# A change to a kernel

A Trainium2 kernel in raw Bass for eight cores. Each change is traced through the code before it is run; then its result is given, and at the end why.

## The inputs

From the reference program:

~~~python
D_MODEL = 1024
BATCH = 8
SEQ = 2048
DEPTH = 2
N_MIXERS = 2
SB_HEADS = 16
SB_HEAD_DIM = D_MODEL // SB_HEADS
Q_BLOCK = 128
D_RNN = (D_MODEL * 5) // 4
LRU_BLOCKS = 10
LRU_BLOCK_W = D_RNN // LRU_BLOCKS
CONV_W = 4
LRU_C = 8.0
D_FF = ((8 * D_MODEL // 3 + 127) // 128) * 128
N_SUB = 3
MACARON_W = 0.5
EPS = 1e-6
N_SB_LAYERS = (DEPTH + 1) // 2
N_LRU_LAYERS = DEPTH // 2
def setup_inputs(seed: int = 0) -> dict:
    key = jax.random.key(seed)
    ks = jax.random.split(key, 24)
    D = D_MODEL
    f32 = jnp.float32
    nrm = lambda k, shape, s: jax.random.normal(k, shape, f32) * s
    x = nrm(ks[0], (BATCH, SEQ, D), 1.0)
    c = nrm(ks[1], (BATCH, D), 1.0)
    mod_w = nrm(ks[2], (DEPTH, D, N_SUB * 3 * D), 0.2 * D ** -0.5)
    mod_b = nrm(ks[3], (DEPTH, N_SUB * 3 * D), 0.05)
    norm_g = 1.0 + nrm(ks[4], (DEPTH, N_SUB, D), 0.02)
    ffn_w_gu = nrm(ks[5], (DEPTH, 2, D, 2 * D_FF), D ** -0.5)
    ffn_w_down = nrm(ks[6], (DEPTH, 2, D_FF, D), D_FF ** -0.5)
    sb_w_qkv = nrm(ks[7], (N_SB_LAYERS, D, 3 * D), D ** -0.5)
    sb_w_o = nrm(ks[8], (N_SB_LAYERS, D, D), D ** -0.5)
    lru_w_in = nrm(ks[9], (N_LRU_LAYERS, D, 2 * D_RNN), D ** -0.5)
    lru_conv_w = nrm(ks[10], (N_LRU_LAYERS, CONV_W, D_RNN), CONV_W ** -0.5)
    lru_conv_b = nrm(ks[11], (N_LRU_LAYERS, D_RNN), 0.02)
    lru_w_r = nrm(ks[12], (N_LRU_LAYERS, LRU_BLOCKS, LRU_BLOCK_W, LRU_BLOCK_W), LRU_BLOCK_W ** -0.5)
    lru_b_r = nrm(ks[13], (N_LRU_LAYERS, D_RNN), 0.1)
    lru_w_i = nrm(ks[14], (N_LRU_LAYERS, LRU_BLOCKS, LRU_BLOCK_W, LRU_BLOCK_W), LRU_BLOCK_W ** -0.5)
    lru_b_i = nrm(ks[15], (N_LRU_LAYERS, D_RNN), 0.1)
    a_c = jax.random.uniform(ks[16], (N_LRU_LAYERS, D_RNN), f32, 0.9, 0.999)
    a0 = a_c ** (1.0 / LRU_C)
    lru_lambda = jnp.log(a0) - jnp.log1p(-a0)
    lru_w_out = nrm(ks[17], (N_LRU_LAYERS, D_RNN, D), D_RNN ** -0.5)
    final_norm_g = 1.0 + nrm(ks[18], (D,), 0.02)
    return {"x": x, "c": c, "mod_w": mod_w, "mod_b": mod_b, "norm_g": norm_g,
            "ffn_w_gu": ffn_w_gu, "ffn_w_down": ffn_w_down,
            "sb_w_qkv": sb_w_qkv, "sb_w_o": sb_w_o,
            "lru_w_in": lru_w_in, "lru_conv_w": lru_conv_w, "lru_conv_b": lru_conv_b,
            "lru_w_r": lru_w_r, "lru_b_r": lru_b_r, "lru_w_i": lru_w_i, "lru_b_i": lru_b_i,
            "lru_lambda": lru_lambda, "lru_w_out": lru_w_out, "final_norm_g": final_norm_g}
~~~

## The kernel

This version passes the check below. Parts that the changes do not touch are left out, as marked.

~~~python
import contextlib
import numpy as np
import concourse.bass as bass
import concourse.mybir as mybir
from concourse.bass_utils import run_bass_kernel_spmd
F32 = mybir.dt.float32
BF16 = mybir.dt.bfloat16
AF = mybir.ActivationFunctionType
ALU = mybir.AluOpType
EPS = 1e-6
LRU_C = 8.0
S, D, DFF, DRNN, DEPTH = 2048, 1024, 2816, 1280, 2
KD, NT, NB, KF, KR = D // 128, S // 512, S // 128, DFF // 128, DRNN // 128
NU = 18
GROUPS = ((0, 8), (8, 8), (16, 6))
NSLOT, SLOT = 3, 4096
TH = S // 2
O_C = 0
O_MODB = KD
O_G = O_MODB + DEPTH * 9 * KD
O_FG = O_G + DEPTH * 3 * KD
O_CW = O_FG + KD
O_CB = O_CW + KR * 4
O_BR = O_CB + KR
O_BI = O_BR + KR
O_LAM = O_BI + KR
NSM = O_LAM + KR
NCONST = 4 * 128
class Sig:
    def __init__(self, nc, name, known):
        self.sem = nc.alloc_semaphore(name=name)
        self.name = name
        self.n = 0
        self.at = {}
        self.known = known
    def mark(self, key, step=1):
        self.n += step
        self.at[key] = self.n
        return step
    def value(self, key):
        if self.known is None:
            return 1
        return self.known[self.name][key]
class Line:
    def __init__(self, h):
        self.h = h
        self.seen = {}
    def wait_ge(self, sig, key):
        v = sig.value(key)
        if v > self.seen.get(sig.name, 0):
            self.seen[sig.name] = v
            self.h.wait_ge(sig.sem, v)
def host_consts():
    j = np.arange(128)[:, None]
    s = np.arange(128)[None, :]
    ones = np.ones((128, 128), np.float32)
    negUI = -(j >= s).astype(np.float32)
    negLs = -(j < s).astype(np.float32)
    tri = (j < s).astype(np.float32)
    return np.ascontiguousarray(np.concatenate([ones, negUI, negLs, tri], axis=1))
def colmajor(v):
    v = np.asarray(v, np.float32).reshape(-1, 128)
    return np.ascontiguousarray(v.T)
def host_smalls(b, inputs):
    sm = np.zeros((128, NSM), np.float32)
    sm[:, O_C:O_C + KD] = colmajor(inputs["c"][b])
    for l in range(DEPTH):
        sm[:, O_MODB + l * 9 * KD: O_MODB + (l + 1) * 9 * KD] = colmajor(inputs["mod_b"][l])
        sm[:, O_G + l * 3 * KD: O_G + (l + 1) * 3 * KD] = colmajor(inputs["norm_g"][l].reshape(-1))
    sm[:, O_FG:O_FG + KD] = colmajor(inputs["final_norm_g"])
    cw = np.asarray(inputs["lru_conv_w"][0], np.float32)
    sm[:, O_CW:O_CW + KR * 4] = cw.T.reshape(KR, 128, 4).transpose(1, 0, 2).reshape(128, KR * 4)
    for o, nm in ((O_CB, "lru_conv_b"), (O_BR, "lru_b_r"), (O_BI, "lru_b_i"), (O_LAM, "lru_lambda")):
        sm[:, o:o + KR] = colmajor(inputs[nm][0])
    return sm
def downs(g):
    return [(0, 512), (512, 512)] if g == len(GROUPS) - 1 else [(o, 256) for o in range(0, D, 256)]
def mod_pumps():
    at = {("norm", 0, 0): [(0, u) for u in range(4)]}
    todo = [(0, u) for u in range(4, NU)]
    for g, (g0, gn) in enumerate(GROUPS):
        for pu in range(gn // 2):
            at["pu", 0, 0, g, pu] = [todo.pop(0)] if todo else []
        for du in range(len(downs(g))):
            at["du", 0, 0, g, du] = [todo.pop(0)] if todo and g < 2 else []
    assert not todo
    return at
PUMPS = mod_pumps()
LRU_ITS = [(half, ug) for half in range(2) for ug in range(KR // 2)]
NEXT = {(0, 0): (0, 1), (0, 1): (0, 2), (0, 2): (1, 0), (1, 0): (1, 1), (1, 1): (1, 2), (1, 2): (2, 0)}
LO_PARTS = (range(0, 6), range(6, KR))
LO_AT = {3: (0, 0, 0), 4: (0, 0, 1), 5: (0, 1, 0), 6: (0, 1, 1), 8: (1, 0, 0), 9: (1, 0, 1)}
def lo_groups(og):
    return [(o, t) for o in range(4 * og, 4 * og + 4) for t in range(2)]
def keyblocks(qc):
    return list(range(4 * qc + 3, -1, -1))
def first_col(qc, kb):
    return max(0, 128 * (kb - 4 * qc))
STEPS = [(hg, hp, qc, kb) for hg in range(4) for hp in range(2) for qc in range(NT) for kb in keyblocks(qc)]
FIRST = {}
for _i, (_hg, _hp, _qc, _kb) in enumerate(STEPS):
    FIRST.setdefault((_hg, _hp, _qc), _i)
LAST = {(hg, hp, qc): FIRST[hg, hp, qc] + 4 * qc + 3 for hg, hp, qc in FIRST}
def side_jobs():
    jobs = []
    mods = [(1, u) for u in range(NU)]
    def qk(hg, hp, t):
        for kind in ("q", "k"):
            jobs.append(((kind, hg, hp, t), ("qk", hg, hp), 2, 4, FIRST[hg, 0, 0] if hp else FIRST.get((hg - 1, 1, 0), -1),
                         FIRST[hg, hp, t] - 4))
    def v(hg, tb):
        jobs.append((("v", hg, tb), ("v", hg), 1, 4, FIRST[hg - 1, 0, 0] + 2 if hg else -1, FIRST[hg, 0, tb // 4] + 1 - tb % 4))
    def wo(hg, t, first, due):
        for o in range(KD):
            jobs.append((("wo", hg, o, t), ("wo", hg), 1, 2, first, due))
    def mod(n):
        for _ in range(n):
            l, u = mods.pop(0)
            jobs.append((("mod", l, u), ("mod", l, u), 2, 3, 0, len(STEPS) - 2))
# ... lines 120 to 138 left out
def side_plan(jobs):
# ... lines 140 to 144 left out
    for i in range(-1, len(STEPS)):
# ... lines 146 to 148 left out
        while todo and (late >= 0 or (credit >= todo[0][3] and todo[0][4] <= i)):
            n, p, parts, cost, first, due = todo.pop(0)
            assert first <= i
            at[i].append((n, p, p == parts - 1))
            credit = max(credit - cost, -6)
            late -= 1
    assert not todo
    return at
JOBS = side_jobs()
SIDE = side_plan(JOBS)
JOB_NO = {job[0]: n for n, job in enumerate(JOBS)}
JOB_OUT = {"q": "qkv_set", "k": "qkv_set", "v": "qkv_set", "wo": "x_set", "mod": "mod_add"}
def weight_units(T):
    gu = [T["ffn_w_gu"][l, f].rearrange("(k p) c -> p k c", p=128) for l in range(2) for f in range(2)]
    qkv = T["sb_w_qkv"][0].rearrange("(k p) c -> p k c", p=128)
    win = T["lru_w_in"][0].rearrange("(k p) c -> p k c", p=128)
    units = []
    def mods(place):
        for l, u in PUMPS.get(place, []):
            src = T["mod_w"][l].rearrange("(k p) c -> p k c", p=128)[:, :, u * 512:(u + 1) * 512]
            units.append((("mod", l, u), [(src, 0, KD, 512)], "mod_mm", (l, u)))
    def ffn(l, f):
        for g, (g0, gn) in enumerate(GROUPS):
            for pu in range(gn // 2):
                c0 = (g0 + 2 * pu) * 128
                wgu = gu[l * 2 + f]
                units.append((("gu", l, f, g, pu),
                              [(wgu[:, :, c0:c0 + 256], 0, KD, 256),
                               (wgu[:, :, DFF + c0:DFF + c0 + 256], KD * 256, KD, 256)],
                              "up_mm", (l, f, g0 + 2 * pu + 1, NT - 1)))
                mods(("pu", l, f, g, pu))
            wd = T["ffn_w_down"][l, f][g0 * 128:(g0 + gn) * 128, :].rearrange("(k p) c -> p k c", p=128)
            for du, (c0, cn) in enumerate(downs(g)):
                units.append((("down", l, f, g, du), [(wd[:, :, c0:c0 + cn], 0, gn, cn)],
                              "down_mm", (l, f, g, (c0 + cn) // 128 - 1, NT - 1)))
                mods(("du", l, f, g, du))
    mods(("norm", 0, 0))
    ffn(0, 0)
    for job, unit, parts, cost, first, due in JOBS:
        if units[-1][0] == unit or units[-2][0] == unit:
            continue
        if unit[0] == "qk":
            c0 = (2 * unit[1] + unit[2]) * 128
            units.append((unit, [(qkv[:, :, c0:c0 + 128], 0, KD, 128), (qkv[:, :, D + c0:D + c0 + 128], KD * 128, KD, 128)],
                          "side_mm", ("k", unit[1], unit[2], NT - 1)))
        elif unit[0] == "v":
            c0 = 2 * D + unit[1] * 256
            units.append((unit, [(qkv[:, :, c0:c0 + 256], 0, KD, 256)], "side_mm", ("v", unit[1], NB - 1)))
        elif unit[0] == "wo":
            wo = T["sb_w_o"][0][unit[1] * 256:unit[1] * 256 + 256, :].rearrange("(k p) c -> p k c", p=128)
            units.append((unit, [(wo, 0, 2, D)], "side_mm" if unit[1] < 3 else "wo_mm", ("wo", unit[1], KD - 1, NT - 1)))
        else:
            src = T["mod_w"][unit[1]].rearrange("(k p) c -> p k c", p=128)[:, :, unit[2] * 512:(unit[2] + 1) * 512]
# ... lines 202 to 206 left out
    def lo(half, part, og):
        ks = LO_PARTS[part]
        src = T["lru_w_out"][0][ks[0] * 128:(ks[-1] + 1) * 128, og * 512:og * 512 + 512].rearrange("(k p) c -> p k c", p=128)
        units.append((("lo", half, part, og), [(src, 0, len(ks), 512)], "lo_mm", (half, part, 4 * og + 3, 1)))
    def win_unit(kind, i, c0):
        units.append(((kind, i), [(win[:, :, c0:c0 + 256], 0, KD, 256)], kind + "_mm", (i, 1)))
    win_unit("xb", 0, DRNN)
# ... lines 214 to 224 left out
SIGS = ("consts_in", "cbf_in", "x_in0", "x_in1", "x_in2", "x_in3", "w_in0", "w_in1", "w_in2", "out0", "out1",
# ... lines 226 to 234 left out
def build_once(known):
    nc = bass.Bass("TRN2", target_bir_lowering=False)
    T = {}
    for name, shape in (("x", [D, S]), ("smalls", [128, NSM]), ("consts", [128, NCONST]),
# ... lines 239 to 242 left out
        T[name] = nc.dram_tensor(name, shape, F32, kind="ExternalInput").ap()
    out_ap = nc.dram_tensor("out", [D, S], F32, kind="ExternalOutput").ap()
    sig = {n: Sig(nc, n, known) for n in SIGS}
    def sb(name, shape, dt):
        return nc.alloc_sbuf_tensor(name, list(shape), dt)
    xT = sb("xT", [128, KD, S], F32)
    hT = sb("hT", [128, KD, S], BF16)
# ... lines 250 to 267 left out
    pairs = [nc.alloc_psum_tensor(f"bank{i}", [128, 2, 512], F32) for i in range(4)]
    banks = [pairs[i // 2][:, i % 2, :] for i in range(8)]
    def scratch(*tiles):
        with contextlib.ExitStack() as stack:
            return [stack.enter_context(nc.sbuf_tensor(n, list(shape), dt)) for n, shape, dt in tiles]
    actT, sg0, sg1, onT0, onT1 = scratch(
        ("actT", [128, 8, S], BF16), ("sg0", [128, 512], F32), ("sg1", [128, 512], F32),
        ("onT0", [128, KD, 512], F32), ("onT1", [128, KD, 512], F32))
    onT = [onT0, onT1]
    sgs = [sg0, sg1]
# ... lines 278 to 289 left out
    units = weight_units(T)
    slot_of = {u[0]: i % NSLOT for i, u in enumerate(units)}
    def wview(unit, off, a, b):
        return wslots[slot_of[unit]][:, off:off + a * b].rearrange("p (a b) -> p a b", a=a)
    def cols(t):
        return slice(t * 512, (t + 1) * 512)
    def x_final(l, sub, t):
        return {(0, 0): ("x", t), (0, 1): ("f", 0, 0, 2, KD - 1, t), (0, 2): ("wo", 3, KD - 1, t),
                (1, 0): ("f", 0, 1, 2, KD - 1, t), (1, 1): ("f", 1, 0, 2, KD - 1, t),
                (1, 2): ("lo", t // 2, 1, KD - 1, t % 2), (2, 0): ("f", 1, 1, 2, KD - 1, t)}[l, sub]
    PHASES = ((0, 0), (0, 1), (0, 2), (1, 0), (1, 1), (1, 2))
    def tensor_engine(h):
        q = Line(h)
        def mm(out, lhsT, rhs, first, final, skip=False):
            return h.matmul(out, lhsT=lhsT, rhs=rhs, start=first, stop=final, skip_group_check=skip)
        def wait_unit(unit):
            q.wait_ge(sig[f"w_in{slot_of[unit]}"], unit)
        def mod_unit(l, u, b, before):
            wait_unit(("mod", l, u))
            if before is not None:
                q.wait_ge(*before)
            wv = wview(("mod", l, u), 0, KD, 512)
            for fl in range(4):
                for k in range(KD):
                    ins = mm(banks[b][:, fl:fl + 1], wv[:, k, fl * 128:(fl + 1) * 128], cact[:, k:k + 1], k == 0, k == KD - 1)
            ins.then_inc(sig["mod_mm"].sem, sig["mod_mm"].mark((l, u)))
        def pump(place, b, before):
            for l, u in PUMPS.get(place, []):
                mod_unit(l, u, b, before)
                before = (sig["mod_add"], (l, u))
        def norm_sum(l, sub, t):
            q.wait_ge(sig["sq_set"], (l, sub, t))
            if t > 0:
                q.wait_ge(sig["inv_set"], (l, sub, t - 1))
            for k in range(KD):
                ins = mm(banks[7][:], ones_bf, sq[:, k, :], k == 0, k == KD - 1)
            ins.then_inc(sig["norm_mm"].sem, sig["norm_mm"].mark((l, sub, t)))
        def first_norm():
            q.wait_ge(sig["cbf_in"], 0)
            norm_sum(0, 0, 0)
            q.wait_ge(sig["cact_set"], 0)
            pump(("norm", 0, 0), 6, None)
            for t in range(1, NT):
                norm_sum(0, 0, t)
        def ffn(l, f):
            sub = 2 * f
            nl, nsub = NEXT[l, sub]
            n = 0
            nd = 0
            pumped = (sig["mod_add"], (0, 3))
            for g, (g0, gn) in enumerate(GROUPS):
                for pu in range(gn // 2):
                    unit = ("gu", l, f, g, pu)
                    wait_unit(unit)
                    wg, wu = wview(unit, 0, KD, 256), wview(unit, KD * 256, KD, 256)
                    for cc in range(2):
                        fa = g0 + 2 * pu + cc
                        for t in range(NT):
                            r = n % 2
                            q.wait_ge(sig["h_set"], (l, sub, t))
                            if n >= 2:
                                q.wait_ge(sig["silu_set"], (l, f, n - 2))
                            for k in range(KD):
                                ins = mm(banks[r][:], wg[:, k, cc * 128:(cc + 1) * 128], hT[:, k, cols(t)], k == 0, k == KD - 1)
                            ins.then_inc(sig["gate_up_mm"].sem, sig["gate_up_mm"].mark((l, f, fa, t)))
                            if n >= 2:
                                q.wait_ge(sig["act_set"], (l, f, n - 2))
                            for k in range(KD):
                                ins = mm(banks[2 + r][:], wu[:, k, cc * 128:(cc + 1) * 128], hT[:, k, cols(t)], k == 0, k == KD - 1)
                            ins.then_inc(sig["up_mm"].sem, sig["up_mm"].mark((l, f, fa, t)))
                            n += 1
                    pump(("pu", l, f, g, pu), 6, pumped)
                    if PUMPS.get(("pu", l, f, g, pu)):
                        pumped = (sig["mod_add"], PUMPS["pu", l, f, g, pu][-1])
                for du, (c0, cn) in enumerate(downs(g)[:4 if g < 2 else 0]):
                    unit = ("down", l, f, g, du)
                    wait_unit(unit)
                    for o in (2 * du, 2 * du + 1):
                        for t in range(NT):
                            down(l, f, g, unit, c0, cn, o, t, nd)
                            nd += 1
                    pump(("du", l, f, g, du), 6, pumped)
                    if PUMPS.get(("du", l, f, g, du)):
                        pumped = (sig["mod_add"], PUMPS["du", l, f, g, du][-1])
            for t in range(NT):
                for o in range(KD):
                    du = o // 4
                    unit = ("down", l, f, 2, du)
                    wait_unit(unit)
                    down(l, f, 2, unit, *downs(2)[du], o, t, nd)
                    nd += 1
                    if o == 3 and t > 0:
                        norm_sum(nl, nsub, t - 1)
            norm_sum(nl, nsub, NT - 1)
        def down(l, f, g, unit, c0, cn, o, t, nd):
            g0, gn = GROUPS[g]
            wd = wview(unit, 0, gn, cn)
            if nd >= 2:
                q.wait_ge(sig["x_set"], ("n", l, f, nd - 2))
            q.wait_ge(sig["act_set"], (l, f, (g0 + gn - 1) * NT + t))
            for k in range(gn):
                ins = mm(banks[4 + nd % 2][:], wd[:, k, o * 128 - c0:(o + 1) * 128 - c0], actT[:, k, cols(t)], k == 0, k == gn - 1)
            ins.then_inc(sig["down_mm"].sem, sig["down_mm"].mark((l, f, g, o, t)))
        def side(i):
            for n, p, done in SIDE[i]:
                job, unit, parts = JOBS[n][:3]
                kind = job[0]
                bank = banks[4 + n % 3]
                if p == 0:
                    wait_unit(unit)
                    if n >= 3:
                        before = JOBS[n - 3][0]
                        q.wait_ge(sig[JOB_OUT[before[0]]], before[1:] if before[0] == "mod" else before)
                if kind in ("q", "k"):
                    hg, hp, t = job[1:]
                    q.wait_ge(sig["h_set"], (0, 1, t))
                    wqk = wview(unit, 0 if kind == "q" else KD * 128, KD, 128)
                    for k in range(4 * p, 4 * p + 4):
                        ins = mm(bank, wqk[:, k, :], hT[:, k, cols(t)], k == 0, k == KD - 1)
                elif kind == "v":
                    hg, tb = job[1:]
                    q.wait_ge(sig["h_set"], (0, 1, tb // 4))
                    wv = wview(unit, 0, KD, 256)
                    for k in range(KD):
# ... lines 414 to 425 left out
                if done and kind == "mod":
                    ins.then_inc(sig["mod_mm"].sem, sig["mod_mm"].mark(job[1:]))
                elif done:
                    ins.then_inc(sig["side_mm"].sem, sig["side_mm"].mark(job))
        def attention():
            def z_mm(i):
# ... lines 432 to 437 left out
                for s in range(2):
                    pr = slice(64 * s, 64 * s + 64)
                    ins = mm(banks[s][:, c:512], kT[pr, hp, kb * 128:(kb + 1) * 128],
                             qT[pr, hp, qc * 512 + c:qc * 512 + 512], True, True)
                ins.then_inc(sig["z_mm"].sem, sig["z_mm"].mark(i))
            def r_mm(i, m, part):
                hg, hp, qc, kb = STEPS[i]
                c = first_col(qc, kb)
                for s in range(2):
                    ins = mm(banks[2 + s][:, c:512], m, sp_sb[i % 2][:, s, c:512], False, True, skip=True)
                ins.then_inc(sig["r_mm"].sem, sig["r_mm"].mark((i, part)))
            def r_zero():
                for s in range(2):
                    mm(banks[2 + s], zeros_bf[:, :], hT[:, 0, 0:512], True, True)
            def o_mm(i):
# ... lines 453 to 462 left out
                for s in range(2):
                    ins = mm(banks[7][64 * s:64 * s + 64, c:512], vv[hg % 2][:, kb, hp * 128 + s * 64:hp * 128 + s * 64 + 64],
                             w_sb[i % 2][:, s, c:512], False, True, skip=True)
                ins.then_inc(sig["o_mm"].sem, sig["o_mm"].mark(i))
            last = len(STEPS) - 1
            q.wait_ge(sig["zeros_set"], 0)
# ... lines 469 to 490 left out
            for o in range(KD):
                if o >= 4:
                    q.wait_ge(sig["x_set"], ("wo", 3, o - 4, NT - 1))
                for k in range(2):
                    ins = mm(banks[o % 4], wo[:, k, o * 128:(o + 1) * 128], oT[:, k, cols(NT - 1)], k == 0, k == 1)
                ins.then_inc(sig["wo_mm"].sem, sig["wo_mm"].mark(("wo", 3, o, NT - 1)))
            for t in range(NT):
                norm_sum(0, 2, t)
        def lru():
            last = len(LRU_ITS) - 1
            def xbranch(i, c, ts):
# ... lines 502 to 506 left out
                for t in ts:
                    q.wait_ge(sig["h_set"], (1, 1, 2 * half + t))
                    for k in range(KD):
                        ins = mm(banks[t], wx[:, k, c * 128:(c + 1) * 128], hT[:, k, cols(2 * half + t)], k == 0, k == KD - 1)
                if ts[-1] == 1:
                    ins.then_inc(sig["xb_mm"].sem, sig["xb_mm"].mark((i, c)))
            def gates_ri(i, c, t):
                n_ = 2 * LRU_ITS[i][1] + c
                q.wait_ge(sig["xcb_set"], (i, c))
                for j in range(2):
# ... lines 517 to 526 left out
                    ins = mm(banks[6 + j], wri[:, w0:w0 + 128], xcb[c][:, cols(t)], True, True)
                    ins.then_inc(sig["ri_mm"].sem, sig["ri_mm"].mark((i, c, t, j)))
            def gate(i, c):
                half, ug = LRU_ITS[i]
# ... lines 531 to 534 left out
                for t in range(2):
                    q.wait_ge(sig["h_set"], (1, 1, 2 * half + t))
                    for k in range(KD):
                        ins = mm(banks[2 + 2 * c + t], wga[:, k, c * 128:(c + 1) * 128], hT[:, k, cols(2 * half + t)], k == 0, k == KD - 1)
                ins.then_inc(sig["gate_mm"].sem, sig["gate_mm"].mark((i, c)))
            def out_group(half, part, o, t, bank):
                unit = ("lo", half, part, o // 4)
# ... lines 542 to 545 left out
                for n, k in enumerate(ks):
                    ins = mm(bank, wo[:, n, o % 4 * 128:o % 4 * 128 + 128], yT[:, k, cols(t)], n == 0, n == len(ks) - 1)
                ins.then_inc(sig["lo_mm"].sem, sig["lo_mm"].mark((half, part, o, t)))
            def out_proj(i, which):
                half, part, og = LO_AT[i]
# ... lines 551 to 601 left out
    def scalar_engine(h):
        q = Line(h)
        def act(out, in_, func, name, key, **kw):
            h.activation(out=out, in_=in_, func=func, **kw).then_inc(sig[name].sem, sig[name].mark(key))
        def square(l, sub, t):
            final = x_final(l, sub, t)
            if final[0] == "x":
                q.wait_ge(sig[f"x_in{t}"], t)
            else:
                q.wait_ge(sig["x_set"], final)
            if t > 0:
                q.wait_ge(sig["norm_mm"], (l, sub, t - 1))
            act(sq[:], xT[:, :, cols(t)], AF.Square, "sq_set", (l, sub, t))
        def shifted(l, sub, t, ks):
            q.wait_ge(sig["mod_fin"], (l, sub))
            for k in ks:
                q.wait_ge(sig["ntmp_set"], (l, sub, t, k))
                c = sub * 3 * KD + k
                act(hT[:, k, cols(t)], ntmp[k % 2][:], AF.Identity, "h_set", (l, sub, t) if k == KD - 1 else (l, sub, t, k),
                    bias=modv[l][:, c:c + 1], scale=1.0)
        def inv_root(l, sub, t):
            q.wait_ge(sig["norm_mm"], (l, sub, t))
            act(banks[7][:], banks[7][:], AF.Ln, "log_set", (l, sub, t), bias=float(D * EPS), scale=1.0)
            q.wait_ge(sig["log_set"], (l, sub, t))
            if t >= 2:
                q.wait_ge(sig["ntmp_set" if l < 2 else "on_set"], (l, sub, t - 2, KD - 1) if l < 2 else (t - 2, KD - 1))
            act(inv[t % 2][:], banks[7][:], AF.Exp, "inv_set", (l, sub, t), scale=-0.5)
        def norm(l, sub, ts):
            for t in ts:
                if t > ts[0]:
                    inv_root(l, sub, t - 1)
                    if l < 2:
                        shifted(l, sub, t - 1, range(0, 4))
                square(l, sub, t)
                if t > ts[0] and l < 2:
                    shifted(l, sub, t - 1, range(4, KD))
            inv_root(l, sub, ts[-1])
            if l < 2:
                shifted(l, sub, ts[-1], range(KD))
        def ffn(l, f):
            for n in range(KF * NT):
                q.wait_ge(sig["gate_up_mm"], (l, f, n // NT, n % NT))
                if n >= 2:
                    q.wait_ge(sig["act_set"], (l, f, n - 2))
                act(sgs[n % 2][:], banks[n % 2][:], AF.Silu, "silu_set", (l, f, n))
            norm(*NEXT[l, 2 * f], range(NT))
        def attention():
            def e_op(i):
                c = first_col(*STEPS[i][2:])
                q.wait_ge(sig["z_mm"], i)
                if i >= 3:
                    q.wait_ge(sig["w_set"], i - 3)
                act(e_sb[i % 3][:, :, c:512], pairs[0][:, :, c:512], AF.Exp, "e_set", i, scale=0.125)
            def sp_op(i):
                qc, kb = STEPS[i][2:]
                c = first_col(qc, kb)
                if kb >= 4 * qc:
                    q.wait_ge(sig["tri_set"], i)
                else:
                    q.wait_ge(sig["e_set"], i)
                if i >= 2:
                    q.wait_ge(sig["r_mm"], (i - 2, "local" if i - 2 == LAST[STEPS[i - 2][:3]] else "rest"))
                act(sp_sb[i % 2][:, :, c:512], e_sb[i % 3][:, :, c:512], AF.Ln, "sp_set", i, bias=1.0, scale=1.0)
            def E_op(i):
                c = first_col(*STEPS[i][2:])
                q.wait_ge(sig["r_mm"], (i, "local"))
                if i >= 2:
                    q.wait_ge(sig["w_set"], i - 2)
                act(E_sb[i % 2][:, :, c:512], pairs[1][:, :, c:512], AF.Exp, "E_set", i)
            e_op(0)
            sp_op(0)
            for i in range(len(STEPS)):
                if i + 1 < len(STEPS):
                    e_op(i + 1)
                E_op(i)
                if i + 1 < len(STEPS):
                    sp_op(i + 1)
            norm(0, 2, range(NT))
        def lru():
            last = len(LRU_ITS) - 1
            def xbranch(i, c):
                half, ug = LRU_ITS[i]
                q.wait_ge(sig["xb_mm"], (i, c))
                if half == 0:
                    act(halo[:, 2 * ug + c, :], banks[1][:, 508:512], AF.Copy, "halo_set", (i, c))
                if i > 0:
                    q.wait_ge(sig["conv_set"], (i - 1, c, 3))
                act(xbp[c][:, 4:4 + TH].rearrange("p (a b) -> p a b", a=2), pairs[0][:, :, :], AF.Copy, "xb_set", (i, c))
            def cast(i, c):
                q.wait_ge(sig["conv_set"], (i, c, 3))
                if i > 0:
                    q.wait_ge(sig["ri_mm"], (i - 1, c, 1, 1))
                act(xcb[c][:, :], xc[c][:, :], AF.Copy, "xcb_set", (i, c))
# ... lines 695 to 702 left out
            def decay(i, c):
                n_ = 2 * LRU_ITS[i][1] + c
                q.wait_ge(sig["r_set"], (i, c, 1))
                act(ra[c][:, :], ra[c][:, :], AF.Exp, "a_set", (i, c), scale=lruc[:, n_:n_ + 1])
            def beta(i, c):
                q.wait_ge(sig["aa_set"], (i, c))
                act(bt[c], bt[c], AF.Sqrt, "beta_set", (i, c), bias=1.0, scale=-1.0)
            def gelu_gate(i, c):
                q.wait_ge(sig["gate_mm"], (i, c))
                if i > 0:
                    q.wait_ge(sig["y_set"], (i - 1, c))
                else:
                    q.wait_ge(sig["norm_mm"], (1, 1, NT - 1))
                act(gg[c].rearrange("p (a b) -> p a b", a=2), pairs[1 + c][:, :, :], AF.Gelu_apprx_tanh, "gelu_set", (i, c))
# ... lines 717 to 730 left out
                    cast(i + 1, 1)
                    gates_ri(i + 1, 0, 0)
                    gates_ri(i + 1, 0, 1)
                    gates_ri(i + 1, 1, 0)
                    if i + 2 <= last:
                        xbranch(i + 2, 1)
                    gates_ri(i + 1, 1, 1)
                    decay(i + 1, 0)
                    decay(i + 1, 1)
                    beta(i + 1, 0)
                    beta(i + 1, 1)
            q.wait_ge(sig["y_set"], (last, 1))
            norm(1, 2, range(NT))
        q.wait_ge(sig["consts_in"], 0)
        act(cact[:], sm[:, O_C:O_C + KD], AF.Silu, "cact_set", 0)
        norm(0, 0, range(NT))
        ffn(0, 0)
        attention()
        ffn(0, 1)
        ffn(1, 0)
        lru()
        ffn(1, 1)
    def vector_engine(h):
        q = Line(h)
        def done(ins, name, key):
            ins.then_inc(sig[name].sem, sig[name].mark(key))
        def mod_add(l, u, b):
            q.wait_ge(sig["mod_mm"], (l, u))
            ob = O_MODB + l * 9 * KD + u * 4
            done(h.tensor_tensor(out=modv[l][:, u * 4:(u + 1) * 4], in0=banks[b][:, 0:4], in1=sm[:, ob:ob + 4], op=ALU.add),
                 "mod_add", (l, u))
        def pump(place):
            for l, u in PUMPS.get(place, []):
                mod_add(l, u, 6)
        def mod_scale(l, sub):
            og = O_G + l * 3 * KD + sub * KD
            A = Asc[l][:, sub * KD:(sub + 1) * KD]
            q.wait_ge(sig["mod_add"], (l, 6 * sub + 3))
            done(h.scalar_tensor_tensor(out=A, in0=modv[l][:, (sub * 3 + 1) * KD:(sub * 3 + 2) * KD], scalar=1.0,
                                        in1=sm[:, og:og + KD], op0=ALU.add, op1=ALU.mult), "mod_fin", (l, sub, 0))
            q.wait_ge(sig["mod_fin"], (l, sub, 0))
            done(h.tensor_scalar(out=A, in0=A, scalar1=float(np.sqrt(D)), scalar2=None, op0=ALU.mult), "mod_fin", (l, sub))
        def mod_gate(l, sub):
            q.wait_ge(sig["mod_add"], (l, 6 * sub + 5))
            done(h.tensor_scalar(out=gsc[l][:, sub * KD:(sub + 1) * KD], in0=modv[l][:, (sub * 3 + 2) * KD:(sub * 3 + 3) * KD],
                                 scalar1=1.0, scalar2=1.0 if sub == 1 else 0.5, op0=ALU.add, op1=ALU.mult),
                 "mod_fin", (l, sub, "gate"))
            q.wait_ge(sig["mod_fin"], (l, sub, "gate"))
        def scaled(l, sub, t, k):
            final = x_final(l, sub, t)
            if final[0] == "x":
                q.wait_ge(sig[f"x_in{t}"], t)
            else:
                q.wait_ge(sig["x_set"], (*final[:-2], k, final[-1]))
            q.wait_ge(sig["inv_set"], (l, sub, t))
            if l == 2:
                q.wait_ge(sig["on_set"], "gain")
                if t >= 2:
                    q.wait_ge(sig[f"out{t % 2}"], t - 2)
                done(h.scalar_tensor_tensor(out=onT[t % 2][:, k, :], in0=xT[:, k, cols(t)], scalar=fgs[:, k:k + 1],
                                            in1=inv[t % 2][:], op0=ALU.mult, op1=ALU.mult), "on_set", (t, k))
                return
            q.wait_ge(sig["mod_fin"], (l, sub))
            n = t * KD + k - 2
            if n >= 0:
                q.wait_ge(sig["h_set"], (l, sub, n // KD) if n % KD == KD - 1 else (l, sub, n // KD, n % KD))
            done(h.scalar_tensor_tensor(out=ntmp[k % 2][:], in0=xT[:, k, cols(t)],
                                        scalar=Asc[l][:, sub * KD + k:sub * KD + k + 1], in1=inv[t % 2][:],
                                        op0=ALU.mult, op1=ALU.mult), "ntmp_set", (l, sub, t, k))
        def finish(l, sub, ts, update):
# ... lines 801 to 803 left out
            for t in ts:
                for o in range(KD):
                    update(o, t)
                    if o < 4 and t > ts[0] + 1:
                        scaled(l, sub, t - 2, 4 + o)
                    elif o >= 4 and t > ts[0]:
                        scaled(l, sub, t - 1, o - 4)
            for k in range(4, KD):
                scaled(l, sub, ts[-1] - 1, k)
            for k in range(KD):
                scaled(l, sub, ts[-1], k)
        def first_norm():
            done(h.memset(zeros_bf[:], 0.0), "zeros_set", 0)
            q.wait_ge(sig["consts_in"], 0)
            done(h.tensor_scalar(out=fgs[:, :], in0=sm[:, O_FG:O_FG + KD], scalar1=float(np.sqrt(D)), scalar2=None, op0=ALU.mult),
                 "on_set", "gain")
            pump(("norm", 0, 0))
            mod_scale(0, 0)
            for t in range(NT):
                for k in range(KD):
                    scaled(0, 0, t, k)
        def resid(l, sub, b, o, t, *keys):
            done(h.scalar_tensor_tensor(out=xT[:, o, cols(t)], in0=banks[b][:], scalar=gsc[l][:, sub * KD + o:sub * KD + o + 1],
                                        in1=xT[:, o, cols(t)], op0=ALU.mult, op1=ALU.add), "x_set", keys[0])
            for key in keys[1:]:
                sig["x_set"].at[key] = sig["x_set"].n
        def ffn(l, f):
            nd = 0
            for g, (g0, gn) in enumerate(GROUPS):
                for pu in range(gn // 2):
                    for cc in range(2):
                        fa = g0 + 2 * pu + cc
                        for t in range(NT):
                            n = fa * NT + t
                            q.wait_ge(sig["up_mm"], (l, f, fa, t))
                            q.wait_ge(sig["silu_set"], (l, f, n))
                            if g > 0:
                                q.wait_ge(sig["down_mm"], (l, f, g - 1, KD - 1, t))
                            done(h.tensor_tensor(out=actT[:, fa - g0, cols(t)], in0=banks[2 + n % 2][:], in1=sgs[n % 2][:], op=ALU.mult),
                                 "act_set", (l, f, n))
                    pump(("pu", l, f, g, pu))
                if (l, f, g) == (0, 0, 0):
                    mod_gate(0, 0)
                if g == 2:
                    break
                for o in range(KD):
                    for t in range(NT):
                        down_update(l, f, g, o, t, nd)
                        nd += 1
                    if o % 2:
                        pump(("du", l, f, g, o // 2))
            finish(*NEXT[l, 2 * f], range(NT), lambda o, t: down_update(l, f, 2, o, t, nd + t * KD + o))
        def down_update(l, f, g, o, t, nd):
            q.wait_ge(sig["down_mm"], (l, f, g, o, t))
            if g > 0:
                q.wait_ge(sig["x_set"], ("f", l, f, g - 1, o, t))
            resid(l, 2 * f, 4 + nd % 2, o, t, ("f", l, f, g, o, t), ("n", l, f, nd))
# ... lines 861 to 883 left out
        def attention():
            def tri_op(i):
                qc, kb = STEPS[i][2:]
                c = first_col(qc, kb)
                if kb >= 4 * qc:
                    q.wait_ge(sig["e_set"], i)
                    done(h.tensor_tensor(out=e_sb[i % 3][:, :, c:c + 128], in0=e_sb[i % 3][:, :, c:c + 128], in1=tri[:, :].unsqueeze(1).broadcast_to([128, 2, 128]), op=ALU.mult),
                         "tri_set", i)
            def w_op(i):
                qc, kb = STEPS[i][2:]
                c = first_col(qc, kb)
                q.wait_ge(sig["E_set"], i)
                if kb >= 4 * qc:
                    q.wait_ge(sig["tri_set"], i)
                if i >= 2:
                    q.wait_ge(sig["o_mm"], i - 2)
                done(h.tensor_tensor(out=w_sb[i % 2][:, :, c:512], in0=e_sb[i % 3][:, :, c:512], in1=E_sb[i % 2][:, :, c:512], op=ALU.mult),
                     "w_set", i)
            def o_out(i):
                hg, hp, qc, kb = STEPS[i]
                q.wait_ge(sig["o_mm"], i)
                if hg > 0:
                    q.wait_ge(sig["side_mm"], ("wo", hg - 1, KD - 1, qc))
                done(h.tensor_copy(out=oT[:, hp, cols(qc)], in_=banks[7]), "o_set", (hg, hp, qc))
            side(-1)
            tri_op(0)
            for i in range(len(STEPS)):
                crowded = len(SIDE[i - 1]) > 3
                if i > 0 and crowded:
                    side(i - 1)
                if i + 1 < len(STEPS):
                    tri_op(i + 1)
                if i > 0 and i - 1 == LAST[STEPS[i - 1][:3]]:
                    o_out(i - 1)
                if i > 0 and not crowded:
                    side(i - 1)
                w_op(i)
            side(len(STEPS) - 1)
            o_out(len(STEPS) - 1)
            for o in range(KD):
                q.wait_ge(sig["wo_mm"], ("wo", 3, o, NT - 1))
                q.wait_ge(sig["x_set"], ("wo", 2, o, NT - 1))
                resid(0, 1, o % 4, o, NT - 1, ("wo", 3, o, NT - 1))
            mod_scale(0, 2)
            mod_gate(0, 2)
            for t in range(NT):
                for k in range(KD):
                    scaled(0, 2, t, k)
        def lru():
            last = len(LRU_ITS) - 1
            def head(i, c):
                half, ug = LRU_ITS[i]
                if half == 1:
                    q.wait_ge(sig["halo_set"], (i - 5, c))
                    q.wait_ge(sig["conv_set"], (i - 1, c, 3))
                    done(h.tensor_copy(out=xbp[c][:, 0:4], in_=halo[:, 2 * ug + c, :]), "head_set", (i, c))
# ... lines 940 to 979 left out
            def update(half, part, o, t, b):
                q.wait_ge(sig["lo_mm"], (half, part, o, t))
                if part:
                    q.wait_ge(sig["x_set"], ("lo", half, 0, o, t))
                resid(1, 1, b, o, 2 * half + t, ("lo", half, part, o, t))
            def updates(i, which):
                half, part, og = LO_AT[i]
                for g in which:
                    update(half, part, *lo_groups(og)[g], 6 + g % 2)
# ... lines 989 to 1027 left out
    def gpsimd_engine(h):
        q = Line(h)
        h.dma_start(out=cbf[:], in_=T["consts"][:, 0:384]).then_inc(sig["cbf_in"].sem, sig["cbf_in"].mark(0, 16))
        state = {"next": 0}
        def load_to(n):
            while state["next"] < min(n, len(units)):
                i = state["next"]
                name, pieces = units[i][:2]
                if i >= NSLOT:
                    q.wait_ge(sig[units[i - NSLOT][2]], units[i - NSLOT][3])
                s_in = sig[f"w_in{i % NSLOT}"]
                for src, off, a, b in pieces:
                    dst = wslots[i % NSLOT][:, off:off + a * b].rearrange("p (a b) -> p a b", a=a)
                    h.dma_start(out=dst, in_=src).then_inc(s_in.sem, s_in.mark(name, 16))
                state["next"] += 1
        index = {u[0]: i for i, u in enumerate(units)}
        def ix(i, c):
            q.wait_ge(sig["conv_set"], (i, c, 3))
            q.wait_ge(sig["i_set"], (i, c, 1))
            h.tensor_tensor(out=ib[c][:, :], in0=ib[c][:, :], in1=xc[c][:, :], op=ALU.mult).then_inc(
                sig["ix_set"].sem, sig["ix_set"].mark((i, c)))
        def aa(i, c):
            q.wait_ge(sig["a_set"], (i, c))
            if i > 0:
                q.wait_ge(sig["y_set"], (i - 1, c))
            else:
                q.wait_ge(sig["h_set"], (1, 1, NT - 1))
            h.tensor_tensor(out=bt[c], in0=ra[c][:, :], in1=ra[c][:, :], op=ALU.mult).then_inc(
                sig["aa_set"].sem, sig["aa_set"].mark((i, c)))
        last = len(LRU_ITS) - 1
        for i in range(-1, last):
            load_to(index["gate", i + 1] + (2 if i in LO_AT else 1))
            if i + 3 <= last:
                load_to(index["xb", i + 3] + 1)
            ix(i + 1, 0)
            load_to(index["gate", i + 2] + 1 if i + 2 <= last else index["lo", 1, 1, 0] + 1)
            ix(i + 1, 1)
            aa(i + 1, 0)
            aa(i + 1, 1)
        load_to(len(units))
    def sync_engine(h):
        q = Line(h)
        c_in = sig["consts_in"]
        h.dma_start(out=sm[:], in_=T["smalls"][:, :]).then_inc(c_in.sem, c_in.mark(0, 16))
        h.dma_start(out=tri[:], in_=T["consts"][:, 384:512]).then_inc(c_in.sem, c_in.mark(0, 16))
        xsrc = T["x"].rearrange("(k p) s -> p k s", p=128)
        for t in range(NT):
            if t > 0:
                q.wait_ge(sig["mod_mm"], (0, t))
            x_in = sig[f"x_in{t}"]
            h.dma_start(out=xT[:, :, cols(t)], in_=xsrc[:, :, cols(t)]).then_inc(x_in.sem, x_in.mark(t, 16))
        dst = out_ap.rearrange("(k p) s -> p k s", p=128)
        for t in range(NT):
            o_out = sig[f"out{t % 2}"]
            for k0 in range(0, KD, 4):
                q.wait_ge(sig["on_set"], (t, k0 + 3))
                h.dma_start(out=dst[:, k0:k0 + 4, cols(t)], in_=onT[t % 2][:, k0:k0 + 4, :]).then_inc(o_out.sem, o_out.mark(t, 16))
        q.wait_ge(sig["out0"], NT - 2)
        q.wait_ge(sig["out1"], NT - 1)
    with nc.Block() as block:
        block.tensor(tensor_engine)
        block.scalar(scalar_engine)
        block.vector(vector_engine)
        block.gpsimd(gpsimd_engine)
        block.sync(sync_engine)
    return nc, {n: s.at for n, s in sig.items()}
def build_program():
    _, known = build_once(None)
    nc, _ = build_once(known)
    return nc
_W_NAMES = ["mod_w", "ffn_w_gu", "ffn_w_down", "sb_w_qkv", "sb_w_o", "lru_w_in", "lru_w_r", "lru_w_i", "lru_w_out"]
def make_in_maps(inputs, B):
# ... lines 1100 to 1108 left out
_CACHE = {}
def kernel(**inputs):
    B = np.asarray(inputs["x"]).shape[0]
    if "nc" not in _CACHE:
        _CACHE["nc"] = build_program()
    in_maps = make_in_maps(inputs, B)
    res = run_bass_kernel_spmd(_CACHE["nc"], in_maps, core_ids=list(range(B)))
    return np.stack([np.ascontiguousarray(np.asarray(r["out"], np.float32).T) for r in res.results], axis=0)
~~~

## The check

Each version is built for the chip and then run in the instruction-level simulator with its race detector on. The run must end, and the outputs must be finite and agree with the reference within bounds. A version can fail by a data race, a semaphore race, a deadlock, NaN or inf, wrong values, a read of memory that it has not written, or a refusal by the build. The simulator fills memory that was never written with NaN and refuses most reads of bytes that still belong to an earlier tile.

## Change 1, to the kernel above

~~~diff
--- before.py
+++ after.py
@@ -75,6 +75,15 @@
     return sm
 def downs(g):
     return [(0, 512), (512, 512)] if g == len(GROUPS) - 1 else [(o, 256) for o in range(0, D, 256)]
+def up_blocks(g):
+    pus = list(range(GROUPS[g][1] // 2))
+    return [pus[:2]] + [[pu] for pu in pus[2:]] if g == 0 else [[pu] for pu in pus]
+def up_order(g, pus):
+    if len(pus) == 2:
+        return [(pu, cc, t) for t in range(NT) for pu in pus for cc in range(2)]
+    return [(pu, cc, t) for pu in pus for cc in range(2) for t in range(NT)]
+UP_ALL = [(GROUPS[g][0] + 2 * pu + cc, t) for g in range(len(GROUPS)) for pus in up_blocks(g) for pu, cc, t in up_order(g, pus)]
+UP_NO = {ft: n for n, ft in enumerate(UP_ALL)}
 def mod_pumps():
     at = {("norm", 0, 0): [(0, u) for u in range(4)]}
     todo = [(0, u) for u in range(4, NU)]
@@ -169,14 +178,16 @@
             units.append((("mod", l, u), [(src, 0, KD, 512)], "mod_mm", (l, u)))
     def ffn(l, f):
         for g, (g0, gn) in enumerate(GROUPS):
-            for pu in range(gn // 2):
-                c0 = (g0 + 2 * pu) * 128
-                wgu = gu[l * 2 + f]
-                units.append((("gu", l, f, g, pu),
-                              [(wgu[:, :, c0:c0 + 256], 0, KD, 256),
-                               (wgu[:, :, DFF + c0:DFF + c0 + 256], KD * 256, KD, 256)],
-                              "up_mm", (l, f, g0 + 2 * pu + 1, NT - 1)))
-                mods(("pu", l, f, g, pu))
+            for pus in up_blocks(g):
+                for pu in pus:
+                    c0 = (g0 + 2 * pu) * 128
+                    wgu = gu[l * 2 + f]
+                    units.append((("gu", l, f, g, pu),
+                                  [(wgu[:, :, c0:c0 + 256], 0, KD, 256),
+                                   (wgu[:, :, DFF + c0:DFF + c0 + 256], KD * 256, KD, 256)],
+                                  "up_mm", (l, f, g0 + 2 * pu + 1, NT - 1)))
+                for pu in pus:
+                    mods(("pu", l, f, g, pu))
             wd = T["ffn_w_down"][l, f][g0 * 128:(g0 + gn) * 128, :].rearrange("(k p) c -> p k c", p=128)
             for du, (c0, cn) in enumerate(downs(g)):
                 units.append((("down", l, f, g, du), [(wd[:, :, c0:c0 + cn], 0, gn, cn)],
@@ -328,39 +339,39 @@
             q.wait_ge(sig["cbf_in"], 0)
             norm_sum(0, 0, 0)
             q.wait_ge(sig["cact_set"], 0)
+            norm_sum(0, 0, 1)
             pump(("norm", 0, 0), 6, None)
-            for t in range(1, NT):
-                norm_sum(0, 0, t)
         def ffn(l, f):
             sub = 2 * f
             nl, nsub = NEXT[l, sub]
-            n = 0
             nd = 0
             pumped = (sig["mod_add"], (0, 3))
             for g, (g0, gn) in enumerate(GROUPS):
-                for pu in range(gn // 2):
-                    unit = ("gu", l, f, g, pu)
-                    wait_unit(unit)
-                    wg, wu = wview(unit, 0, KD, 256), wview(unit, KD * 256, KD, 256)
-                    for cc in range(2):
+                for pus in up_blocks(g):
+                    for pu, cc, t in up_order(g, pus):
+                        unit = ("gu", l, f, g, pu)
+                        wait_unit(unit)
+                        wg, wu = wview(unit, 0, KD, 256), wview(unit, KD * 256, KD, 256)
                         fa = g0 + 2 * pu + cc
-                        for t in range(NT):
-                            r = n % 2
-                            q.wait_ge(sig["h_set"], (l, sub, t))
-                            if n >= 2:
-                                q.wait_ge(sig["silu_set"], (l, f, n - 2))
-                            for k in range(KD):
-                                ins = mm(banks[r][:], wg[:, k, cc * 128:(cc + 1) * 128], hT[:, k, cols(t)], k == 0, k == KD - 1)
-                            ins.then_inc(sig["gate_up_mm"].sem, sig["gate_up_mm"].mark((l, f, fa, t)))
-                            if n >= 2:
-                                q.wait_ge(sig["act_set"], (l, f, n - 2))
-                            for k in range(KD):
-                                ins = mm(banks[2 + r][:], wu[:, k, cc * 128:(cc + 1) * 128], hT[:, k, cols(t)], k == 0, k == KD - 1)
-                            ins.then_inc(sig["up_mm"].sem, sig["up_mm"].mark((l, f, fa, t)))
-                            n += 1
-                    pump(("pu", l, f, g, pu), 6, pumped)
-                    if PUMPS.get(("pu", l, f, g, pu)):
-                        pumped = (sig["mod_add"], PUMPS["pu", l, f, g, pu][-1])
+                        n = UP_NO[fa, t]
+                        r = n % 2
+                        if (l, f, g, pu, cc) == (0, 0, 0, 0, 0) and 1 <= t <= 2:
+                            norm_sum(0, 0, t + 1)
+                        q.wait_ge(sig["h_set"], (l, sub, t))
+                        if n >= 2:
+                            q.wait_ge(sig["silu_set"], (l, f, n - 2))
+                        for k in range(KD):
+                            ins = mm(banks[r][:], wg[:, k, cc * 128:(cc + 1) * 128], hT[:, k, cols(t)], k == 0, k == KD - 1)
+                        ins.then_inc(sig["gate_up_mm"].sem, sig["gate_up_mm"].mark((l, f, n)))
+                        if n >= 2:
+                            q.wait_ge(sig["act_set"], (l, f, n - 2))
+                        for k in range(KD):
+                            ins = mm(banks[2 + r][:], wu[:, k, cc * 128:(cc + 1) * 128], hT[:, k, cols(t)], k == 0, k == KD - 1)
+                        ins.then_inc(sig["up_mm"].sem, sig["up_mm"].mark((l, f, fa, t)))
+                    for pu in pus:
+                        pump(("pu", l, f, g, pu), 6, pumped)
+                        if PUMPS.get(("pu", l, f, g, pu)):
+                            pumped = (sig["mod_add"], PUMPS["pu", l, f, g, pu][-1])
                 for du, (c0, cn) in enumerate(downs(g)[:4 if g < 2 else 0]):
                     unit = ("down", l, f, g, du)
                     wait_unit(unit)
@@ -386,7 +397,7 @@
             wd = wview(unit, 0, gn, cn)
             if nd >= 2:
                 q.wait_ge(sig["x_set"], ("n", l, f, nd - 2))
-            q.wait_ge(sig["act_set"], (l, f, (g0 + gn - 1) * NT + t))
+            q.wait_ge(sig["act_set"], (l, f, UP_NO[g0 + gn - 1, t]))
             for k in range(gn):
                 ins = mm(banks[4 + nd % 2][:], wd[:, k, o * 128 - c0:(o + 1) * 128 - c0], actT[:, k, cols(t)], k == 0, k == gn - 1)
             ins.then_inc(sig["down_mm"].sem, sig["down_mm"].mark((l, f, g, o, t)))
@@ -638,9 +649,26 @@
             inv_root(l, sub, ts[-1])
             if l < 2:
                 shifted(l, sub, ts[-1], range(KD))
+        def first_norm(t):
+            if t == 0:
+                square(0, 0, 0)
+                inv_root(0, 0, 0)
+                square(0, 0, 1)
+                shifted(0, 0, 0, range(KD))
+                inv_root(0, 0, 1)
+                square(0, 0, 2)
+            else:
+                shifted(0, 0, t, range(KD))
+                if t == 1:
+                    inv_root(0, 0, 2)
+                    square(0, 0, 3)
+                elif t == 2:
+                    inv_root(0, 0, 3)
         def ffn(l, f):
-            for n in range(KF * NT):
-                q.wait_ge(sig["gate_up_mm"], (l, f, n // NT, n % NT))
+            for n, (fa, t) in enumerate(UP_ALL):
+                if (l, f) == (0, 0) and t > 0 and UP_ALL.index((0, t)) == n:
+                    first_norm(t)
+                q.wait_ge(sig["gate_up_mm"], (l, f, n))
                 if n >= 2:
                     q.wait_ge(sig["act_set"], (l, f, n - 2))
                 act(sgs[n % 2][:], banks[n % 2][:], AF.Silu, "silu_set", (l, f, n))
@@ -743,7 +771,7 @@
             norm(1, 2, range(NT))
         q.wait_ge(sig["consts_in"], 0)
         act(cact[:], sm[:, O_C:O_C + KD], AF.Silu, "cact_set", 0)
-        norm(0, 0, range(NT))
+        first_norm(0)
         ffn(0, 0)
         attention()
         ffn(0, 1)
@@ -819,9 +847,8 @@
                  "on_set", "gain")
             pump(("norm", 0, 0))
             mod_scale(0, 0)
-            for t in range(NT):
-                for k in range(KD):
-                    scaled(0, 0, t, k)
+            for k in range(KD):
+                scaled(0, 0, 0, k)
         def resid(l, sub, b, o, t, *keys):
             done(h.scalar_tensor_tensor(out=xT[:, o, cols(t)], in0=banks[b][:], scalar=gsc[l][:, sub * KD + o:sub * KD + o + 1],
                                         in1=xT[:, o, cols(t)], op0=ALU.mult, op1=ALU.add), "x_set", keys[0])
@@ -830,18 +857,21 @@
         def ffn(l, f):
             nd = 0
             for g, (g0, gn) in enumerate(GROUPS):
-                for pu in range(gn // 2):
-                    for cc in range(2):
+                for pus in up_blocks(g):
+                    for pu, cc, t in up_order(g, pus):
                         fa = g0 + 2 * pu + cc
-                        for t in range(NT):
-                            n = fa * NT + t
-                            q.wait_ge(sig["up_mm"], (l, f, fa, t))
-                            q.wait_ge(sig["silu_set"], (l, f, n))
-                            if g > 0:
-                                q.wait_ge(sig["down_mm"], (l, f, g - 1, KD - 1, t))
-                            done(h.tensor_tensor(out=actT[:, fa - g0, cols(t)], in0=banks[2 + n % 2][:], in1=sgs[n % 2][:], op=ALU.mult),
-                                 "act_set", (l, f, n))
-                    pump(("pu", l, f, g, pu))
+                        n = UP_NO[fa, t]
+                        if (l, f, g, pu, cc) == (0, 0, 0, 0, 0) and t > 0:
+                            for k in range(KD):
+                                scaled(0, 0, t, k)
+                        q.wait_ge(sig["up_mm"], (l, f, fa, t))
+                        q.wait_ge(sig["silu_set"], (l, f, n))
+                        if g > 0:
+                            q.wait_ge(sig["down_mm"], (l, f, g - 1, KD - 1, t))
+                        done(h.tensor_tensor(out=actT[:, fa - g0, cols(t)], in0=banks[2 + n % 2][:], in1=sgs[n % 2][:], op=ALU.mult),
+                             "act_set", (l, f, n))
+                    for pu in pus:
+                        pump(("pu", l, f, g, pu))
                 if (l, f, g) == (0, 0, 0):
                     mod_gate(0, 0)
                 if g == 2:
@@ -1072,8 +1102,10 @@
         h.dma_start(out=tri[:], in_=T["consts"][:, 384:512]).then_inc(c_in.sem, c_in.mark(0, 16))
         xsrc = T["x"].rearrange("(k p) s -> p k s", p=128)
         for t in range(NT):
-            if t > 0:
-                q.wait_ge(sig["mod_mm"], (0, t))
+            if t == 1:
+                q.wait_ge(sig["mod_mm"], (0, 2))
+            elif t > 1:
+                q.wait_ge(sig[f"x_in{t - 1}"], t - 1)
             x_in = sig[f"x_in{t}"]
             h.dma_start(out=xT[:, :, cols(t)], in_=xsrc[:, :, cols(t)]).then_inc(x_in.sem, x_in.mark(t, 16))
         dst = out_ap.rearrange("(k p) s -> p k s", p=128)
~~~

### Trace

1. The hunks in order.
 - `up_blocks`, `up_order`, `UP_ALL`, `UP_NO`: a new order of the (fa, t) up-projection steps; group 0 pairs pu 0 and 1 with t outermost.
 - `weight_units.ffn`: the pair's two `gu` units come before its `mods`. Touches the 3 weight slots and `w_in0..2`.
 - Tensor `first_norm`: `norm_sum(0, 0, 1)` moves before `pump`; the sums for t = 2, 3 leave. Banks 7 and 6.
 - Tensor `ffn`: new loop, `n = UP_NO[fa, t]`, `gate_up_mm` keyed `(l, f, n)`, norm sums 2 and 3 placed at pu 0, cc 0, t = 1 and 2. Banks 0 to 3 and 7.
 - `down`: the `act_set` key goes through `UP_NO`.
 - Scalar: new `first_norm(t)`, `ffn` runs over `UP_ALL`, `norm(0, 0, ...)` is replaced.
 - Vector: `first_norm` scales only t = 0; the remaining t go into `ffn`.
 - Sync: x chunk 1 waits for `mod_mm (0, 2)`; chunks 2 and 3 wait for the previous `x_in`.

2. The order tables. Group 0 has `range(4)` pus, so `up_blocks(0)` is [[0,1],[2],[3]]. The first block gives t = 0: (fa 0,1,2,3) at n = 0..3; t = 1 at n = 4..7; t = 3 at n = 12..15. Then pu 2 starts with fa 4, t 0 at n = 16, and fa 7 takes n = 28..31. The count is 16 + 16 = 32 for group 0, 32 for group 1, 24 for group 2, which is 88 = KF * NT. Every pair appears once, and from fa 4 on `UP_NO[fa, t]` equals fa*4 + t.

3. Does `down` still wait for all of its inputs? It waits for `UP_NO[g0 + gn - 1, t]`. For g = 0 that is 28 + t, later than all n = 0..15 and later than fa 4, 5, 6 at the same t. `act_set` is a running count on the Vector engine, so the wait covers every actT row read. This closes with `q.wait_ge(sig["act_set"], (l, f, UP_NO[g0 + gn - 1, t]))`.

4. Weight units. The list starts mod(0,0..3) as units 0..3, gu 0 as 4, gu 1 as 5, mod(0,4) as 6, mod(0,5) as 7. Slots: 0,1,2,0,1,2,0,1. The pair lives in slots 1 and 2 together. Unit 6 waits for unit 3, `mod_mm (0, 3)`. Unit 7 reuses slot 1 and waits for `up_mm (0,0,1,3)`, the mark at n = 13, after which no gu 0 matmul remains. The Tensor engine uses both gu units and then pumps mod 4 and 5, as the list has it. No unit is needed before a release that comes after it, since units 4 and 5 are both resident.

5. Banks 0 to 3 in `ffn`. r = n % 2 follows the issue order, since n counts 0, 1, 2 and so on along `UP_ALL`. Scalar waits for `gate_up_mm (l, f, n)`, Tensor marks exactly that key, and Vector reads `banks[2 + n % 2]` after `up_mm (l, f, fa, t)`. All three engines walk the same list, so the parity and the `n - 2` waits agree.

6. Tensor `first_norm` by hand, since its order changed. The issue order is now:
 - wait `cbf_in`;
 - `norm_sum(0, 0, 0)`, which waits for `sq_set (0,0,0)`;
 - wait `cact_set`;
 - `norm_sum(0, 0, 1)`, which waits for `sq_set (0,0,1)` and, because t > 0, for `inv_set (0,0,0)`;
 - `pump(("norm", 0, 0), 6, None)`, which issues `mod_unit` for u = 0, 1, 2, 3 and marks `mod_mm` as 1, 2, 3, 4.
 So the increment that makes `mod_mm` reach 3 sits behind the wait for `sq_set (0,0,1)` on the same instruction stream. What does that square need?

7. The Scalar side. `first_norm(0)` issues `square(0, 0, 0)`, `inv_root(0, 0, 0)`, `square(0, 0, 1)`, in that order. In `square`, `x_final(0, 0, 1)` is `("x", 1)`, so the line taken is `q.wait_ge(sig[f"x_in{t}"], t)` with t = 1. `sig["x_in1"]` gets one mark of 16, so the wait is for 16. `Line.seen` cannot drop it: this engine has no earlier wait on `x_in1`. The other wait, `norm_mm (0,0,0)`, is met by the first norm sum. `sq_set (0,0,1)` therefore cannot fire before chunk 1 of x has landed.

8. The Sync side. The stream issues `smalls`, `tri`, then the x loop. For t = 0 there is no wait. For t = 1 the line is `if t == 1: q.wait_ge(sig["mod_mm"], (0, 2))`, value 3 from the second build pass. Only afterwards is `dma_start(out=xT[:, :, cols(1)], ...)` issued with `x_in1`. No other printed line loads chunk 1 or increments `x_in1`.

9. The two meet. Tensor holds at `sq_set (0,0,1)`; Scalar holds at `x_in1 >= 16`; Sync holds at `mod_mm >= 3`; the three `mod_unit` calls that would raise it come after the held wait on Tensor. Can Tensor pass its wait and reach the mod matmuls? The Trainium skill's TensorE page ("TensorE: Matmul & The Clock Gate") says that only LDWEIGHTS are pulled ahead and matmuls stay in program order, and the wait stands before both in the stream. Before the change the pump came right after `norm_sum(0, 0, 0)`, so `mod_mm` rose without chunk 1; the move of `norm_sum(0, 0, 1)` in front of the pump, with the retained `mod_mm` gate on chunk 1, closes the cycle.

10. Is there another source of `mod_mm` that could reach 3? `mod_unit` and `side` are the printed markers, and both are Tensor code later in the stream. The other engines: GpSimd loads units 0, 1, 2 and then waits for `mod_mm (0,0)` for unit 3; Vector sets `zeros_bf` and `fgs` and then waits in `mod_add` for `mod_mm (0,0)`. Both are stuck behind the same wait, so nothing breaks the cycle.

11. Does something fail earlier? Up to the stop Tensor writes bank 7 once after `sq_set (0,0,0)`. Scalar applies Ln in place after `norm_mm (0,0,0)` and Exp into `inv[0]` after `log_set`. `cact` is written after `consts_in`. Those accesses are all ordered by waits, and `sq` is not rewritten. No value is NaN here, since x chunk 0 is loaded before `square(0,0,0)`.

12. The remaining places. The later norm sums (t = 2 before n = 4's `h_set` use, t = 3 before n = 8) wait for squares that Scalar issues ahead of the silus at n = 4 and 8: `square(0,0,2)` in `first_norm(0)`, `square(0,0,3)` in `first_norm(1)`. Vector's `scaled(0,0,t,k)` precedes its n = 4, 8 and 12 steps. Ln of chunk 2 in bank 7 has `norm_sum(0,0,3)` behind `inv_set (0,0,2)`. These hold together, but they are never reached.

13. Weighing. One fault was found, certain on every schedule because it is a cycle of program order and semaphore waits and depends on no timing: Tensor to Scalar to Sync to Tensor, within the first norm. No race, NaN or refused operand comes before it among the printed lines. The forecast is a deadlock.

Verdict before the run: it deadlocks (chance of passing: 3 in 100).

### Result

The version deadlocked.

~~~text
DeadlockException: Deadlock detected!
simulate(): machine quiescent with 5 timeline(s) still parked — deadlock:
  Core 0: ACT waits for SP, SP waits for PE, PE waits for ACT.
  Core 0: ACT is stuck at I-17895 (EventSemaphore, just before kernel.py:616): x_in1 (Sem103) is 0 and must be >= 16. SP I-27912 (DMACopy, kernel.py:1110) would add 16, but comes 1 instruction after I-27911, where SP is stuck.
  Core 0: SP is stuck at I-27911 (EventSemaphore, just before kernel.py:1110): mod_mm (Sem113) is 0 and must be >= 3. PE I-99 (Matmult, kernel.py:315) would add 1, but comes 42 instructions after I-57, where PE is stuck; 35 more instructions would add to it.
  Core 0: PE is stuck at I-57 (EventSemaphore, just before kernel.py:315): sq_set (Sem116) is 1 and must be >= 2. ACT I-17896 (Activation, kernel.py:616) would add 1, but comes 1 instruction after I-17895, where ACT is stuck; 26 more instructions would add to it.
  Core 0: DVE is stuck at I-22151 (EventSemaphore, just before kernel.py:788): mod_mm (Sem113) is 0 and must be >= 1. PE I-99 (Matmult, kernel.py:315) would add 1, but comes 42 instructions after I-57, where PE is stuck; 35 more instructions would add to it.
  Core 0: PL is stuck at I-27410 (EventSemaphore, just before kernel.py:1071): mod_mm (Sem113) is 0 and must be >= 1. PE I-99 (Matmult, kernel.py:315) would add 1, but comes 42 instructions after I-57, where PE is stuck; 35 more instructions would add to it.
~~~

## Trying a fix

Step 9 found this cycle: I-57 is Tensor's `sq_set` >= 2 wait, I-17895 Scalar's `x_in1` >= 16, I-27911 Sync's `mod_mm` >= 3. The repair must put the pump before `norm_sum(0, 0, 1)`, which keeps the new gate on chunk 1.

~~~diff
--- before.py
+++ after.py
@@ -340,6 +340,6 @@
             norm_sum(0, 0, 0)
             q.wait_ge(sig["cact_set"], 0)
+            pump(("norm", 0, 0), 6, None)
             norm_sum(0, 0, 1)
-            pump(("norm", 0, 0), 6, None)
         def ffn(l, f):
             sub = 2 * f
~~~

The four pumped units need only their weights, `cact` and Vector's `mod_add`, none of which needs chunk 1, so `mod_mm` reaches 3 and chunk 1 loads. The sum still waits for `inv_set (0,0,0)` before it rewrites bank 7. The risk is what the deadlock hid: the spread norm steps, the paired weight units and left-out users of changed keys. The hand-checked orders agree, so a pass is likely. Chance of passing: 90 in 100.

The patched version passed the check.

The run confirms that the patched version ends with correct outputs and no reported race; it was not run on a chip. The patch cures the cycle. It gives up the early chunk 1 sum, which now follows all four pumped units as before the change. "The repair must put the pump before" is too strong: Sync's chunk 1 gate could instead wait for `x_in0`, which no run tested.

## Why change 1 failed

The rule comes from the code: a wait holds everything later in its own stream, so no increment may sit behind a wait that itself depends on that increment.

A chip would very probably hang too (not run), since the Trainium skill's debugging page ("Debugging Trainium Hangs") names unsatisfiable semaphore waits as a cause of hangs.

The trace in hindsight. Step 9 decided it, with steps 6 to 8 supplying the three waits. The recounted numbers hold: 88 steps, slots 0,1,2,0,1,2,0,1, n = 13 for fa 1 at t = 3, and wait values 2, 16 and 3. Step 10's account of the other two engines matches the message.

The first run could not settle step 12, whose later norm sums were never reached. The patched version keeps their placement and passed, which agrees with that step. The left-out lines carried no weight in the finding.

To carry over. When work that consumes a chunk moves earlier in one engine's stream, follow that chunk's load back through its gate, and check that the gate's increment does not depend on the moved work, whether it sits behind that work in the same stream or waits for it through another.
